# A change to a kernel

A Trainium2 kernel in Tile. Each change is traced through the code before it is run; then its result is given, and at the end why.

## The inputs

From the reference program:

~~~python
D_MODEL = 1024
BATCH = 1
SEQ = 512
DEPTH = 2
N_EVEN = (DEPTH + 1) // 2
N_ODD = DEPTH // 2
HG_HEADS = 4
HG_DK = 128
HG_DV = 128
HG_WIDTH = HG_HEADS * HG_DK
HG_CHUNK = 32
CV_CH = D_MODEL - HG_HEADS * HG_DV
CV_K = 31
IN_COLS = 4 * HG_WIDTH + 2 * CV_CH
POOL_WINDOWS = (2, 4, 8, 16)
POOL_GROUPS = len(POOL_WINDOWS)
POOL_CH = D_MODEL // POOL_GROUPS
MEM_LEN = 256
XA_HEADS = 4
XA_DH = D_MODEL // XA_HEADS
D_FF = -(-(8 * D_MODEL) // (3 * 256)) * 256
ALPHA = (2 * DEPTH) ** 0.25
BETA = (8 * DEPTH) ** -0.25
LN_EPS = 1e-5
RMS_EPS = 1e-6
N_A_LAYERS = DEPTH // 2
N_B_LAYERS = DEPTH - N_A_LAYERS
GLA_HEADS = 4
GLA_KEY_DIM = D_MODEL // 2
GLA_VAL_DIM = D_MODEL
GLA_HK = GLA_KEY_DIM // GLA_HEADS
GLA_HV = GLA_VAL_DIM // GLA_HEADS
GLA_GATE_RANK = 16
GLA_GATE_NORM = 16.0
GLA_CHUNK = 64
A_PROJ = 2 * GLA_KEY_DIM + 2 * GLA_VAL_DIM + GLA_GATE_RANK
SWA_HEAD_DIM = 64
SWA_Q_HEADS = D_MODEL // SWA_HEAD_DIM
SWA_GROUP = 8
SWA_KV_HEADS = SWA_Q_HEADS // SWA_GROUP
def setup_inputs(seed=0):
    out = dict(first_inputs(seed))
    for name, value in second_inputs(seed + 1).items():
        if name != "x":
            out[name + "_2"] = value
    return out
def setup_inputs(seed=0):
    import zlib
    import numpy as np
    out = dict(_drawn_inputs(seed))
    spreads = {}
    factors = {'lb_param': 4.502,
     'mem_ln_g': 8.0,
     'mem_ln_b': 3.469,
     'hg_norm_g': 8.0,
     'cv_b': 5.804,
     'cv_ln_g': 8.0,
     'cv_ln_b': 8.0,
     'pool_scale': 6.3,
     'a_onorm_2': 4.872,
     'kv_norm_2': 8.0,
     'b_sinks_2': 35.172,
     'ln_mlp_2': 3.784,
     'ln_final_2': 7.449}
    for name, (base, spread) in spreads.items():
        noise = np.random.default_rng([zlib.crc32(name.encode()), seed]).standard_normal(out[name].shape)
        drawn = base * np.exp(spread * noise) if base else spread * noise
        out[name] = __import__('jax').numpy.asarray(drawn.astype(out[name].dtype))
    for name, factor in factors.items():
        out[name] = (out[name] * factor).astype(out[name].dtype)
    return out
~~~

## The kernel

This version passes the check below. Parts that the changes do not touch are left out, as marked.

~~~python
from contextlib import ExitStack, contextmanager
import numpy as np
import concourse.bass as bass
import concourse.bacc as bacc
import concourse.tile as tile
from concourse import mybir
from concourse.bass_utils import run_bass_kernel_spmd
F32 = mybir.dt.float32
F32R = mybir.dt.float32r
I32 = mybir.dt.int32
AF = mybir.ActivationFunctionType
ALU = mybir.AluOpType
AX = mybir.AxisListType
ALPHA = 4.0 ** 0.25
LN_EPS = 1e-5
RMS_EPS = 1e-6
HG_SCALE_KEYS = 128
D_FF = 2816
IDENT = 0
TRI = 128
REV = 256
POOLR = 384
NCONST = 448
TRI_B = 448
REV_B = 576
NSHAPE = 704
EACH = ((0,), (1,), (2,), (3,))
HALVES = ((0, 1), (2, 3))
BIAS_W = 384
def shape_constants():
    c = np.zeros((128, NSHAPE), np.float32)
    i = np.arange(128)
    c[:, IDENT:IDENT + 128] = np.eye(128)
    for size, tri, rev in ((32, TRI, REV), (64, TRI_B, REV_B)):
        same = (i[:, None] // size) == (i[None, :] // size)
        c[:, tri:tri + 128] = same & (i[:, None] <= i[None, :])
        c[:, rev:rev + 128] = same & (i[:, None] > i[None, :])
    for g, w in enumerate((2, 4, 8, 16)):
        c[:, POOLR + 16 * g:POOLR + 16 * g + 16] = 1.0 / np.minimum(np.arange(1, 17), w)
    return c
def bucket_onehot():
    m = np.arange(BIAS_W)
    dist = 255 - m
    n = np.maximum(dist, 0)
    large = 16 + (np.log(np.maximum(n, 1) / 16) / np.log(128 / 16) * 16).astype(np.int32)
    bucket = np.where(n < 16, n, np.minimum(large, 31)).astype(np.int32)
    valid = (dist >= 0) & (dist < 128)
    c = np.zeros((33, BIAS_W), np.float32)
    c[bucket[valid], m[valid]] = 1.0
    c[32, ~valid] = 1.0
    return c
class Net:
    def __init__(self, tc, a, ctx):
        self.tc, self.nc, self.a = tc, tc.nc, a
        pool = lambda name, bufs, **kw: ctx.enter_context(tc.tile_pool(name=name, bufs=bufs, **kw))
        self.const = pool("const", 1)
        self.wp = pool("wp", 4)
        self.rawp = pool("rawp", 3)
        self.big = pool("big", 16)
        self.work = pool("work", 2)
# ... lines 61 to 65 left out
        self.consts = self.const.tile([128, NCONST], F32, name="consts")
        nc.sync.dma_start(self.consts, a["consts"][:, :NCONST])
        self.ident = self.consts[:, IDENT:IDENT + 128]
        self.half = self.const.tile([128, 8], F32, name="half")
        nc.gpsimd.memset(self.half, -0.5)
        self.r = []
        for t in range(4):
            self.r.append(self.const.tile([128, 1024], F32, name=f"r{t}"))
# ... lines 74 to 77 left out
    def later(self, by):
        p = self.tc.cur_priority
        self.tc.cur_priority = p + by
        yield
        self.tc.cur_priority = p
    def nm(self, s):
        self.n += 1
        return f"{s}_{self.n}"
    def slot(self, shape, dt=F32, name="s"):
        return self.big.tile(shape, dt, tag="big", name=self.nm(name))
    def wt(self, shape, tag, dt=F32, bufs=2):
        return self.work.tile(shape, dt, tag=tag, name=self.nm(tag), bufs=bufs)
    def st(self, shape, tag, bufs=3):
        return self.small.tile(shape, F32, tag=tag, name=self.nm(tag), bufs=bufs)
    def bank(self, shape):
        return self.mm.tile(shape, F32, tag="mm", name=self.nm("mm"))
    def xbank(self, shape):
        return self.aux.tile(shape, F32, tag="aux", name=self.nm("aux"))
    def bload(self, dst, ap):
        self.nc.gpsimd.dma_start(dst, ap.unsqueeze(0).broadcast_to(list(dst.shape)))
    def bcast(self, ap, tag, width):
        t = self.work.tile([128, width], F32, tag=tag, name=self.nm(tag), bufs=2)
        self.bload(t, ap)
        return t
    def bslot(self, ap):
        t = self.slot([128, 1024], name="gain")
        self.bload(t, ap)
        return t
    def tmp(self):
        return self.wt([128, 512], "tmp", bufs=3)
    def split(self, hi, lo, src):
        self.nc.scalar.activation(hi, src, AF.Copy)
        self.nc.vector.tensor_tensor(lo, src, hi.bitcast(F32), ALU.subtract)
    def chunk(self, W, c0, w=512, k0=0, nk=8, ahead=150, gain=None):
        nc = self.nc
        units = []
        with self.tc.high_priority(offset=ahead):
            for k in range(k0, k0 + nk, 2):
                raw = self.rawp.tile([128, 2, w], F32, tag="raw", name=self.nm("raw"))
                nc.sync.dma_start(
                    raw, W[k * 128:(k + 2) * 128, c0:c0 + w].rearrange("(k p) c -> p k c", p=128))
                u = self.wp.tile([128, 2, 2, w], F32R, tag="w", name=self.nm("w"))
                if gain is None:
                    self.split(u[:, 0], u[:, 1], raw)
                else:
                    for i in range(2):
                        g = gain[:, k + i:k + i + 1]
                        nc.scalar.activation(u[:, 0, i], raw[:, i], AF.Identity, scale=g)
                        nc.vector.scalar_tensor_tensor(u[:, 1, i], raw[:, i], g, u[:, 0, i].bitcast(F32),
                                                       ALU.mult, ALU.subtract)
                units.append(u)
        return units
    def mm3(self, ps, lh, ll, rh, rl, start, stop):
        nc = self.nc
        nc.tensor.matmul(ps, lh, rh, start=start, stop=False)
        nc.tensor.matmul(ps, lh, rl, start=False, stop=False)
        nc.tensor.matmul(ps, ll, rh, start=False, stop=stop)
    def lin_a(self, xT, W, c0, evac, w=512, halves=False, width=512, **kw):
        units = kw.pop("units", None) or self.chunk(W, c0, w, **kw)
        nf = w // 128
        spans = [(0, width // 2), (width // 2, width)] if halves else [(0, width)]
        for t0, t1 in spans:
            ps = [self.bank([128, t1 - t0]) for _ in range(nf)]
            for k in range(8):
                u = units[k // 2]
                xh, xl = xT(k)
                for f in range(nf):
                    sl = slice(f * 128, f * 128 + 128)
                    self.mm3(ps[f], u[:, 0, k % 2, sl], u[:, 1, k % 2, sl],
                             xh[:, t0:t1], xl[:, t0:t1], k == 0, k == 7)
            for f in range(nf):
                evac(f, ps[f], t0, t1)
    def mm_b(self, ps, tiles, xT, units, ks, nk):
        for k in ks:
            u = units[k // 2]
            xh, xl = xT(k)
            for i, t in enumerate(tiles):
                tk = slice(t * 128, t * 128 + 128)
                self.mm3(ps[i], xh[:, tk], xl[:, tk], u[:, 0, k % 2], u[:, 1, k % 2], k == 0, k == nk - 1)
    def lin_b(self, xT, W, c0, evac, w=512, k0=0, nk=8, groups=((0, 1, 2, 3),), **kw):
        units = self.chunk(W, c0, w, k0, nk, **kw)
        for tiles in groups:
            ps = [self.bank([128, w]) for _ in tiles]
            self.mm_b(ps, tiles, xT, units, range(nk), nk)
            for i, t in enumerate(tiles):
                evac(t, ps[i])
    def pair_view(self, hi, lo):
        return lambda k: (hi[k // 4][:, k % 4, :], lo[k // 4][:, k % 4, :])
    def new_xT(self, name="xT", n=2):
        hi = [self.slot([128, 4, 512], F32R, name + "h") for _ in range(n)]
        lo = [self.slot([128, 4, 512], F32R, name + "l") for _ in range(n)]
        return hi, lo
    def transpose4(self, src):
        ps = self.xbank([128, 4, 128])
        for j in range(4):
            self.nc.tensor.transpose(ps[:, j, :], src[:, j * 128:j * 128 + 128], self.ident)
        return ps
    def to_T(self, src, hi, lo, t, half):
        ps = self.transpose4(src)
        tk = slice(t * 128, t * 128 + 128)
        self.split(hi[half][:, :, tk], lo[half][:, :, tk], ps)
    def rstd(self, var, out, eps, scale=None):
        nc = self.nc
        n = out.shape[-1]
        if scale is None:
            nc.gpsimd.tensor_scalar(out, var, eps, None, ALU.add)
        else:
            nc.gpsimd.tensor_scalar(out, var, scale, eps, ALU.mult, ALU.add)
        nc.gpsimd.tensor_tensor(out, out, self.half[:, :n], ALU.pow)
    def ln_stats(self, parts, eps=LN_EPS):
        nc = self.nc
        st = self.st([128, len(parts), 6], "bn")
        for i, p in enumerate(parts):
            nc.vector.bn_stats(st[:, i, :], p)
        mv = self.st([128, 2], "mv")
        nc.vector.bn_aggr(mv, st)
        rs = self.st([128, 1], "rs")
        self.rstd(mv[:, 1:2], rs, eps)
        return mv, rs
    def ln_tile(self, x, g, b, dst=None):
        nc = self.nc
        dst = x if dst is None else dst
        mv, rs = self.ln_stats([x[:, :512], x[:, 512:]])
        nc.vector.scalar_tensor_tensor(dst, x, mv[:, 0:1], g, ALU.subtract, ALU.mult)
        nc.vector.scalar_tensor_tensor(dst, dst, rs[:, 0:1], b, ALU.mult, ALU.add)
    def resid(self, t, ps, c0, first=False):
        r = self.r[t][:, c0:c0 + 512]
        if first:
            self.nc.vector.scalar_tensor_tensor(r, r, ALPHA, ps, ALU.mult, ALU.add)
        else:
            self.nc.vector.tensor_tensor(r, r, ps, ALU.add)
    def hgrn_mixer(self):
        nc, a = self.nc, self.a
        W = a["ab_w_in"][0]
        hi, lo = self.new_xT()
        for t in range(4):
            for half in range(2):
                self.to_T(self.r[t][:, half * 512:half * 512 + 512], hi, lo, t, half)
        xT = self.pair_view(hi, lo)
        pack1 = self.slot([128, 4, 512], name="pack1")
        pack2 = self.slot([128, 4, 512], name="pack2")
        lb, om, hg, cg = (pack1[:, i, :] for i in range(4))
        cb = pack2[:, 2, :]
        cw, cwT = pack2[:, 3, 0:128], pack2[:, 3, 128:256]
        nc.gpsimd.dma_start(cw[0:124, :], a["cv_w"][0, :, 0, :].rearrange("j (c p) -> (j c) p", p=128))
        nc.gpsimd.dma_start(cw[124:128, :], a["cv_b"][0].rearrange("(c p) -> c p", p=128))
        cps = self.xbank([128, 128])
        nc.tensor.transpose(cps, cw, self.ident)
        nc.scalar.activation(cwT, cps, AF.Copy)
        u = self.slot([128, 4, 512], name="u")
        acc = self.slot([128, 4, 512], name="acc")
        def ev_gate(f, ps, t0, t1):
            nc.scalar.activation(u[:, f, t0:t1], ps, AF.Sigmoid)
        def ev_a(f, ps, t0, t1):
            nc.vector.tensor_tensor(u[:, f, t0:t1], u[:, f, t0:t1], ps, ALU.mult)
        self.lin_a(xT, W, 2560, ev_gate, halves=True, units=self.first)
        self.lin_a(xT, W, 2048, ev_a)
        lbr = self.slot([128, 3, 512], name="lbr")
        nc.gpsimd.dma_start(lbr, a["lb_param"].unsqueeze(0).broadcast_to([128, 3, 512]))
        nc.vector.tensor_tensor(om, lbr[:, 0], lbr[:, 1], ALU.max)
        nc.vector.tensor_tensor(om, om, lbr[:, 2], ALU.max)
        for i in range(3):
            nc.vector.tensor_tensor(lbr[:, i], lbr[:, i], om, ALU.subtract)
        nc.scalar.activation(lbr, lbr, AF.Exp)
        nc.vector.tensor_tensor(om, lbr[:, 0], lbr[:, 1], ALU.add)
        nc.vector.tensor_tensor(om, om, lbr[:, 2], ALU.add)
        nc.vector.reciprocal(om, om)
        nc.vector.tensor_tensor(lb, lbr[:, 0], om, ALU.mult)
        nc.vector.tensor_scalar(om, lb, -1.0, 1.0, ALU.mult, ALU.add)
        lf = self.slot([128, 4, 512], name="lf")
        kt = self.slot([128, 4, 512], name="kt")
        ke = self.slot([128, 4, 512], name="ke")
        def ev_f(t, ps):
            nc.scalar.activation(lf[:, t], ps, AF.Sigmoid)
            nc.scalar.activation(kt[:, t], ps, AF.Sigmoid, scale=-1.0)
            nc.vector.tensor_tensor(lf[:, t], lf[:, t], om, ALU.mult)
            nc.vector.tensor_tensor(lf[:, t], lf[:, t], lb, ALU.add)
            nc.vector.tensor_tensor(kt[:, t], kt[:, t], om, ALU.mult)
        self.lin_b(xT, W, 512, ev_f)
        for t in range(4):
            nc.scalar.activation(lf[:, t], lf[:, t], AF.Ln)
        with self.later(3000):
            self.conv(u, acc, cwT)
        qt = self.slot([128, 4, 512], name="qt")
        dec = pack2[:, 3, 256:320].rearrange("p (t h c) -> p t h c", t=4, h=4)
        for t in range(4):
            self.cums(t, lf[:, t], kt[:, t], ke[:, t], qt[:, t], dec[:, t], TRI, REV, 32)
        self.kv(0)
        self.lin_b(xT, W, 0, lambda t, ps: nc.vector.tensor_tensor(qt[:, t], qt[:, t], ps, ALU.mult))
        v = self.slot([128, 4, 512], name="v")
        self.lin_b(xT, W, 1024, lambda t, ps: nc.scalar.activation(v[:, t], ps, AF.Copy))
        g = self.slot([128, 4, 512], name="g")
        self.bload(hg, a["hg_norm_g"][0])
        def ev_g(t, ps):
            nc.scalar.activation(g[:, t], ps, AF.Silu)
            nc.gpsimd.tensor_tensor(g[:, t], g[:, t], hg, ALU.mult)
        self.masked = [pack2[:, i, :].rearrange("p (h t) -> p h t", h=4) for i in range(2)]
        nc.gpsimd.memset(pack2[:, 0:2, :], 0.0)
        col = lambda x: lambda t, h: x[:, t, h * 128:h * 128 + 128]
        self.recur(qt, kt, ke, col(v), dec, TRI, 32, 128, col(qt))
        self.lin_b(xT, W, 1536, ev_g)
        yh, yl = self.new_xT("yT")
        for t in range(4):
            nc.gpsimd.tensor_tensor(qt[:, t], qt[:, t], g[:, t], ALU.mult)
            self.to_T(qt[:, t, :], yh, yl, t, 0)
        self.bload(cg, a["cv_ln_g"][0])
        self.bload(cb, a["cv_ln_b"][0])
        for t in range(4):
            ps = self.xbank([128, 4, 128])
            for f in range(4):
                nc.tensor.transpose(ps[:, f, :], acc[:, f, t * 128:t * 128 + 128], self.ident)
            pf = ps.rearrange("p a b -> p (a b)")
            mv, rs = self.ln_stats([pf])
            cu = self.tmp()
            nc.vector.scalar_tensor_tensor(cu, pf, mv[:, 0:1], cg, ALU.subtract, ALU.mult)
            nc.vector.scalar_tensor_tensor(cu, cu, rs[:, 0:1], cb, ALU.mult, ALU.add)
            nc.scalar.activation(cu, cu, AF.Silu)
            self.to_T(cu, yh, yl, t, 1)
        lg, lb_ = self.gains("ln_mix", 0)
        yT = self.pair_view(yh, yl)
        Wo = a["ab_w_out"][0]
        self.lin_b(yT, Wo, 0, lambda t, ps: self.resid(t, ps, 0, True))
        self.lin_b(yT, Wo, 512, self.tail(512, True, (lg, lb_), self.next_split()), groups=EACH)
    def gains(self, name, l):
        return self.bcast(self.a[name + "_g"][l], "w4k", 1024), self.bcast(self.a[name + "_b"][l], "w4k", 1024)
    def tail(self, c0, first, norm, nxt):
        def ev(t, ps):
            self.resid(t, ps, c0, first)
            if norm is not None:
                self.ln_tile(self.r[t], *norm)
            nxt(t)
        return ev
    def next_split(self):
        hi, lo = self.hi, self.lo = self.new_xT()
        def nxt(t):
            for half in range(2):
                self.to_T(self.r[t][:, half * 512:half * 512 + 512], hi, lo, t, half)
        return nxt
    def next_raw(self):
        self.xraw = [self.slot([128, 4, 512], name="xraw") for _ in range(2)]
        def nxt(t):
            for half in range(2):
                ps = self.transpose4(self.r[t][:, half * 512:half * 512 + 512])
                self.nc.scalar.activation(self.xraw[half][:, :, t * 128:t * 128 + 128], ps, AF.Copy)
        return nxt
    def rms_scale(self, t):
        ss = self.st([128, 1], "ss1")
        sq = self.zbuf()
        self.nc.scalar.activation(sq, self.r[t], AF.Square, accum_out=ss)
        rs = self.st([128, 1], "rs")
        self.rstd(ss, rs, RMS_EPS, 1.0 / 1024)
        return rs, sq
    def zbuf(self):
        return self.slot([128, 1024], name="z")
    def next_rms(self, *gains):
        self.T = [self.new_xT() for _ in gains]
        self.hi, self.lo = self.T[0]
        def nxt(t):
            rs, z = self.rms_scale(t)
            for i, g in enumerate(gains):
                z = self.zbuf() if i else z
                self.nc.vector.scalar_tensor_tensor(z, self.r[t], rs, g, ALU.mult, ALU.mult)
                for half in range(2):
                    self.to_T(z[:, half * 512:half * 512 + 512], *self.T[i], t, half)
        return nxt
    def next_unit(self):
        hi, lo = self.hi, self.lo = self.new_xT()
        def nxt(t):
            rs, z = self.rms_scale(t)
            self.nc.vector.tensor_scalar(z, self.r[t], rs, None, ALU.mult)
            for half in range(2):
                self.to_T(z[:, half * 512:half * 512 + 512], hi, lo, t, half)
        return nxt
    def next_out(self, g, out):
        def nxt(t):
            rs, z = self.rms_scale(t)
            self.nc.vector.scalar_tensor_tensor(z, self.r[t], rs, g, ALU.mult, ALU.mult)
            self.nc.sync.dma_start(out[0, t * 128:(t + 1) * 128, :], z)
        return nxt
    def conv(self, u, acc, cwT):
        nc = self.nc
        for lag in range(31):
            for f in range(4):
                col = cwT[:, 4 * (30 - lag) + f:4 * (30 - lag) + f + 1]
                bias = cwT[:, 124 + f:125 + f]
                src, dst = u[:, f, :512 - lag], acc[:, f, lag:]
                if lag == 0:
                    (nc.gpsimd if f == 3 else nc.vector).tensor_scalar(dst, src, col, bias, ALU.mult, ALU.add)
                elif f == 3:
                    p = self.wt([128, 512], "conv", bufs=1)[:, lag:]
                    nc.scalar.activation(p, src, AF.Identity, scale=col)
                    nc.gpsimd.tensor_tensor(dst, dst, p, ALU.add)
                else:
                    nc.vector.scalar_tensor_tensor(dst, src, col, dst, ALU.mult, ALU.add)
    def cums(self, t, lf, kt, ke, qt, dec, tri, rev, size, scale=1.0):
        nc = self.nc
        pb = self.xbank([128, 512])
        nc.tensor.matmul(pb, self.consts[:, tri:tri + 128], lf, start=True, stop=True)
        pr = self.xbank([128, 512])
        nc.tensor.matmul(pr, self.consts[:, rev:rev + 128], lf, start=True, stop=True)
        nc.scalar.activation(qt, pb, AF.Exp, scale=scale)
        nc.scalar.activation(ke, pr, AF.Exp, scale=scale)
        nc.vector.tensor_tensor(ke, ke, kt, ALU.mult)
        nc.scalar.activation(lf, pb, AF.Exp, scale=-scale)
        nc.vector.tensor_tensor(kt, kt, lf, ALU.mult)
        pd = self.transpose4(qt)
        nc.vector.tensor_copy(dec, pd[:, :, size - 1::size])
    def recur(self, qt, kt, ke, vh, dec, tri, size, dv, out):
        states = {}
        def intra(t):
            states[t] = self.advance(t, qt, kt, ke, vh, dec, states.get(t - 1), tri, size, dv)
            return states[t]
        self.staged(range(4), intra, lambda t, got: self.readout(t, got, states.get(t - 1), vh, size, dv, out))
    def advance(self, t, qt, kt, ke, vh, dec, before, tri, size, dv):
        nc = self.nc
        nch = 128 // size
        ps = self.transpose4(qt[:, t, :])
        qT = self.tmp().rearrange("p (h t) -> p h t", h=4)
        nc.scalar.activation(qT, ps, AF.Copy)
        ps = self.transpose4(kt[:, t, :])
        kT = self.tmp().rearrange("p (h t) -> p h t", h=4)
        nc.scalar.activation(kT, ps, AF.Copy)
        sc = self.xbank([128, 4, 128])
        for h in range(4):
            nc.tensor.matmul(sc[:, h, :], kT[:, h, :], qT[:, h, :], start=True, stop=True)
        P = self.masked[t % 2]
        mask = self.consts[:, tri:tri + 128].bitcast(I32).unsqueeze(1).broadcast_to([128, 4, 128])
        nc.vector.copy_predicated(P, mask, sc)
        new = self.slot([128, nch, 4, dv], name="S")
        per = 512 // dv
# ... lines 408 to 435 left out
                starts += [new[:, c, h, :] for c in range(nch - 1)]
                nc.tensor.matmul(o, P[:, h, :], vh(t, h), start=True, stop=False)
                for c in range(nch):
                    rows = slice(c * size, c * size + size)
                    nc.tensor.matmul(o[rows, :], qT[:, h, rows], starts[c], start=False, stop=True)
            ss = self.st([128, per], "ss")
            sq = self.wt([128, 512], "conv", bufs=1)[:, :dv]
            for h in range(h0, h0 + per):
                nc.scalar.activation(sq, po[:, h - h0, :], AF.Square, accum_out=ss[:, h - h0:h - h0 + 1])
            rs = self.st([128, per], "rso")
            self.rstd(ss, rs, RMS_EPS, 1.0 / dv)
            for h in range(h0, h0 + per):
                nc.scalar.activation(out(t, h), po[:, h - h0, :], AF.Identity, scale=rs[:, h - h0:h - h0 + 1])
    def mem_norm(self):
        nc, a = self.nc, self.a
        g = self.bcast(a["mem_ln_g"], "w4k", 1024)
        b = self.bcast(a["mem_ln_b"], "w4k", 1024)
        m = self.slot([128, 2, 1024], name="mem")
        nc.sync.dma_start(m, a["mem"][0].rearrange("(t p) c -> p t c", p=128))
        memT = self.slot([128, 8, 256], name="memT")
        for t in range(2):
            self.ln_tile(m[:, t, :], g, b)
            for half in range(2):
                ps = self.transpose4(m[:, t, half * 512:half * 512 + 512])
                nc.scalar.activation(memT[:, half * 4:half * 4 + 4, t * 128:t * 128 + 128], ps, AF.Copy)
        nc.sync.dma_start(a["memT"], memT)
        return memT
    def kv(self, l):
        nc, a = self.nc, self.a
        if l == 0:
            memT = self.mem_norm()
        else:
            memT = self.slot([128, 8, 256], name="memT")
            nc.sync.dma_start(memT, a["memT"])
        mh = self.slot([128, 8, 256], F32R, "mh")
        ml = self.slot([128, 8, 256], F32R, "ml")
        self.split(mh, ml, memT)
        self.K = self.slot([128, 8, 256], name="K")
        self.V = self.slot([128, 2, 1024], name="V")
        mT = lambda k: (mh[:, k, :], ml[:, k, :])
        K, V = self.K, self.V
        for c in range(2):
            self.lin_a(mT, a["xa_wk"][l], c * 512,
                       lambda f, ps, t0, t1: nc.scalar.activation(K[:, c * 4 + f, :], ps, AF.Copy), width=256)
        for c in range(2):
            self.lin_b(mT, a["xa_wv"][l], c * 512,
                       lambda t, ps: nc.scalar.activation(V[:, t, c * 512:c * 512 + 512], ps, AF.Copy), groups=((0, 1),))
    def cross(self, l):
        nc, a = self.nc, self.a
        xT = self.pair_view(self.hi, self.lo)
        qh, ql = self.new_xT("q")
        Kh = self.slot([128, 8, 256], F32R, "Kh")
        Kl = self.slot([128, 8, 256], F32R, "Kl")
        Vh = self.slot([128, 2, 1024], F32R, "Vh")
        Vl = self.slot([128, 2, 1024], F32R, "Vl")
        self.split(Kh, Kl, self.K)
        self.split(Vh, Vl, self.V)
        def q_proj(c):
            def ev_q(f, ps, t0, t1):
                self.split(qh[c][:, f, t0:t1], ql[c][:, f, t0:t1], ps)
            self.lin_a(xT, a["xa_wq"][l], c * 512, ev_q, halves=(c == 0))
        def probs(c):
            ph = self.slot([128, 2, 2, 512], F32R, "ph")
            pl = self.slot([128, 2, 2, 512], F32R, "pl")
            def soft(t):
                tk = slice(t * 128, t * 128 + 128)
                sc = self.xbank([128, 2, 256])
                for j in range(2):
                    for d in range(2):
                        self.mm3(sc[:, j, :], qh[c][:, 2 * j + d, tk], ql[c][:, 2 * j + d, tk],
                                 Kh[:, 4 * c + 2 * j + d, :], Kl[:, 4 * c + 2 * j + d, :], d == 0, d == 1)
                mx = self.st([128, 2], "mx")
                nc.vector.reduce_max(mx, sc, axis=AX.X)
                nc.vector.tensor_scalar(mx, mx, -1.0 / 16, None, ALU.mult)
                e = self.tmp().rearrange("p (j m) -> p j m", j=2)
                sm = self.st([128, 2], "sm")
                for j in range(2):
                    nc.scalar.activation(e[:, j, :], sc[:, j, :], AF.Exp, bias=mx[:, j:j + 1], scale=1.0 / 16,
                                         accum_out=sm[:, j:j + 1])
                nc.vector.reciprocal(sm, sm)
                for j in range(2):
                    nc.vector.tensor_scalar(e[:, j, :], e[:, j, :], sm[:, j:j + 1], None, ALU.mult)
                return e
            def turn(t, e):
                tk = slice(t * 128, t * 128 + 128)
                ps = self.transpose4(e.rearrange("p a b -> p (a b)"))
                self.split(ph[:, :, :, tk], pl[:, :, :, tk], ps.rearrange("p (j m) t -> p j m t", j=2))
            self.staged(range(4), soft, turn)
            return ph, pl
        oh, ol = [None] * 2, [None] * 2
        def apply(c, ph, pl):
            oh[c] = self.slot([128, 4, 512], F32R, "oh")
            ol[c] = self.slot([128, 4, 512], F32R, "ol")
            for j in range(2):
                for d in range(2):
                    ps = self.bank([128, 512])
                    col = slice((2 * c + j) * 256 + d * 128, (2 * c + j) * 256 + d * 128 + 128)
                    for mt in range(2):
                        self.mm3(ps, Vh[:, mt, col], Vl[:, mt, col], ph[:, j, mt, :], pl[:, j, mt, :],
                                 mt == 0, mt == 1)
                    self.split(oh[c][:, 2 * j + d, :], ol[c][:, 2 * j + d, :], ps)
        q_proj(0)
        p0 = probs(0)
        q_proj(1)
        p1 = probs(1)
        apply(0, *p0)
        self.out_proj(a["xa_wo"][l], oh, ol, lambda: apply(1, *p1), True, self.gains("ln_xa", l), self.next_split)
    def staged(self, units, first, second):
        prev = None
        for u in units:
            got = first(u)
            if prev is not None:
                second(*prev)
            prev = (u, got)
        second(*prev)
    def out_proj(self, W, oh, ol, between, first, norm, nxt):
        oT = self.pair_view(oh, ol)
        units = self.chunk(W, 0)
        ps = [self.bank([128, 512]) for _ in range(4)]
        self.mm_b(ps, range(4), oT, units, range(4), 8)
        between()
        self.mm_b(ps, range(4), oT, units, range(4, 8), 8)
        for t in range(4):
            self.resid(t, ps[t], 0, first)
        self.lin_b(oT, W, 512, self.tail(512, first, norm, nxt()), groups=EACH)
    def pool_mixer(self):
        nc, a = self.nc, self.a
        ph, pl = self.new_xT("pool")
        sc = self.slot([128, 2, 512], name="psc").rearrange("p a b -> p (a b)")
        self.bload(sc, a["pool_scale"][0])
        units = []
        with self.tc.high_priority(offset=150):
            for g in range(4):
                raw = self.rawp.tile([128, 2, 256], F32, tag="raw", name=self.nm("raw"))
                nc.sync.dma_start(raw, a["pool_w"][0, g].rearrange("(k p) c -> p k c", p=128))
                u = self.wp.tile([128, 2, 2, 256], F32R, tag="w", name=self.nm("w"))
                nc.vector.tensor_tensor(raw, raw, sc[:, g * 256:g * 256 + 256].unsqueeze(1).broadcast_to([128, 2, 256]),
                                        ALU.mult)
                self.split(u[:, 0], u[:, 1], raw)
                units.append(u)
        for g, w in enumerate((2, 4, 8, 16)):
            x = self.xraw[g // 2][:, 2 * (g % 2):2 * (g % 2) + 2, :]
            buf = self.slot([128, 2, 2, 512], name="win")
            cur, lag, i = x, 1, 0
            while lag < w:
                nxt = buf[:, i]
                nc.gpsimd.tensor_copy(nxt[:, :, :lag], cur[:, :, :lag])
                (nc.gpsimd if g < 2 else nc.vector).tensor_tensor(nxt[:, :, lag:], cur[:, :, lag:], cur[:, :, :512 - lag], ALU.add)
                cur, lag, i = nxt, lag * 2, 1 - i
            head = self.tmp()[:, :32].rearrange("p (a b) -> p a b", a=2)
            rec = self.consts[:, POOLR + 16 * g:POOLR + 16 * g + 16].unsqueeze(1).broadcast_to([128, 2, 16])
            nc.gpsimd.tensor_tensor(head, cur[:, :, :16], rec, ALU.mult)
            nc.vector.scalar_tensor_tensor(cur, cur, 1.0 / w, x, ALU.mult, ALU.subtract)
            nc.gpsimd.tensor_tensor(cur[:, :, :16], head, x[:, :, :16], ALU.subtract)
            f = slice(2 * (g % 2), 2 * (g % 2) + 2)
            self.split(ph[g // 2][:, f, :], pl[g // 2][:, f, :], cur)
        lg, lb = self.gains("ln_mix", 1)
        ev = self.tail(512, True, (lg, lb), self.next_split())
        for t in range(4):
            tk = slice(t * 128, t * 128 + 128)
            for c in range(2):
                ps = self.bank([128, 2, 256])
                for j in range(2):
                    for k in range(2):
                        u = units[2 * c + j]
                        self.mm3(ps[:, j, :], ph[c][:, 2 * j + k, tk], pl[c][:, 2 * j + k, tk],
                                 u[:, 0, k], u[:, 1, k], k == 0, k == 1)
                y = ps.rearrange("p a b -> p (a b)")
                if c == 0:
                    self.resid(t, y, 0, True)
                else:
                    ev(t, y)
    def ffn(self, l, nxt):
        nc, a = self.nc, self.a
        xT = self.pair_view(self.hi, self.lo)
        lg, lb = self.gains("ln_ffn", l)
        first = True
        for b0, bw in ((0, 1024), (1024, 1024), (2048, 768)):
            nch = -(-bw // 512)
            hh, hl = self.new_xT("hid", nch)
            for c in range(nch):
                w = min(512, bw - c * 512)
                sg = self.slot([128, 4, 512], name="sg")
                self.lin_a(xT, a["ffn_wg"][l], b0 + c * 512,
                           lambda f, ps, t0, t1: nc.scalar.activation(sg[:, f, t0:t1], ps, AF.Silu),
                           w=w, halves=(first and c == 0))
                def ev_up(f, ps, t0, t1):
                    s = sg[:, f, t0:t1]
                    nc.vector.tensor_tensor(s, s, ps, ALU.mult)
                    self.split(hh[c][:, f, t0:t1], hl[c][:, f, t0:t1], s)
                self.lin_a(xT, a["ffn_wu"][l], b0 + c * 512, ev_up, w=w)
            hT = self.pair_view(hh, hl)
            last = b0 + bw == D_FF
            kw = dict(k0=b0 // 128, nk=bw // 128)
            f0 = first
            self.lin_b(hT, a["ffn_wd"][l], 0, lambda t, ps: self.resid(t, ps, 0, f0), **kw)
            if last:
                self.lin_b(hT, a["ffn_wd"][l], 512, self.tail(512, f0, (lg, lb), nxt()), groups=EACH, **kw)
            else:
                self.lin_b(hT, a["ffn_wd"][l], 512, lambda t, ps: self.resid(t, ps, 512, f0), **kw)
            first = False
    def gla(self):
        nc, a = self.nc, self.a
        W = a["a_w_in_2"][0]
        xT = self.pair_view(self.hi, self.lo)
        nc.gpsimd.dma_start(self.consts[:, TRI:TRI + 256], a["consts"][:, TRI_B:TRI_B + 256])
        pack = self.slot([128, 4, 512], name="pack")
        wg = pack[:32, 2, :]
        glT = pack[:32, 3, :]
        raw = self.rawp.tile([128, 8, 16], F32, tag="raw", name=self.nm("raw"))
        nc.gpsimd.dma_start(raw, W[:, 3072:3088].rearrange("(k p) c -> p k c", p=128))
        wz = self.slot([128, 2, 8, 128], F32R, "wz")
        nc.gpsimd.memset(wz.bitcast(F32), 0.0)
        self.split(wz[:, 0, :, :16], wz[:, 1, :, :16], raw)
        nc.gpsimd.memset(wg, 0.0)
        nc.gpsimd.memset(glT, 1.0)
        nc.gpsimd.dma_start(wg[0:16, :], a["a_w_gk2_2"][0])
        nc.gpsimd.dma_start(wg[16:17, :], a["a_b_gk_2"])
        for t0 in (0, 256):
            ps = self.bank([128, 256])
            for k in range(8):
                xh, xl = xT(k)
                self.mm3(ps, wz[:, 0, k], wz[:, 1, k], xh[:, t0:t0 + 256], xl[:, t0:t0 + 256], k == 0, k == 7)
            nc.scalar.activation(glT[:16, t0:t0 + 256], ps[:16, :], AF.Copy)
        lf = self.slot([128, 4, 512], name="lf")
        for t in range(4):
            ps = self.xbank([128, 512])
# ... lines 663 to 665 left out
            nc.scalar.activation(e, e, AF.Exp, scale=-1.0)
            nc.scalar.activation(e, e, AF.Ln, bias=1.0)
            nc.vector.scalar_tensor_tensor(lf[:, t], ps, 0.0, e, ALU.min, ALU.subtract)
        kt = self.slot([128, 4, 512], name="kt")
        ke = self.slot([128, 4, 512], name="ke")
        qt = self.slot([128, 4, 512], name="qt")
        dec = self.consts[:, POOLR:POOLR + 32].rearrange("p (t h c) -> p t h c", t=4, h=4)
        self.lin_b(xT, W, 512, lambda t, ps: nc.scalar.activation(kt[:, t], ps, AF.Copy), groups=HALVES)
        for t in range(4):
            self.cums(t, lf[:, t], kt[:, t], ke[:, t], qt[:, t], dec[:, t], TRI, REV, 64, scale=1.0 / 16)
        self.lin_b(xT, W, 0, lambda t, ps: nc.vector.scalar_tensor_tensor(
            qt[:, t], ps, 128.0 ** -0.5, qt[:, t], ALU.mult, ALU.mult))
        v = [self.slot([128, 4, 512], name="v") for _ in range(2)]
        for c in range(2):
            self.lin_b(xT, W, 1024 + 512 * c, lambda t, ps: nc.scalar.activation(v[c][:, t], ps, AF.Copy))
        on = self.bcast(a["a_onorm_2"][0], "w4k", 256)
        self.masked = [pack[:, i, :].rearrange("p (h t) -> p h t", h=4) for i in range(2)]
        nc.gpsimd.memset(pack[:, 0:2, :], 0.0)
        vh = lambda t, h: v[h // 2][:, t, (h % 2) * 256:(h % 2) * 256 + 256]
        self.recur(qt, kt, ke, vh, dec, TRI, 64, 256, vh)
        g = [self.slot([128, 4, 512], name="g") for _ in range(2)]
        for c in range(2):
            def ev_g(t, ps):
                nc.scalar.activation(g[c][:, t], ps, AF.Silu)
                gv = g[c][:, t].rearrange("p (h d) -> p h d", h=2)
                nc.gpsimd.tensor_tensor(gv, gv, on.unsqueeze(1).broadcast_to([128, 2, 256]), ALU.mult)
            self.lin_b(xT, W, 2048 + 512 * c, ev_g)
        yh, yl = self.new_xT("yT")
        for c in range(2):
# ... lines 695 to 698 left out
        Wo = a["a_w_out_2"][0]
        self.lin_b(yT, Wo, 0, lambda t, ps: self.resid(t, ps, 0))
        nxt = self.next_rms(self.bslot(a["ln_mlp_2"][0]))
        self.lin_b(yT, Wo, 512, self.tail(512, False, None, nxt), groups=EACH)
    def mlp(self, l, nxt):
        nc, a = self.nc, self.a
        xT = self.pair_view(self.hi, self.lo)
        for b in range(4):
            hh, hl = self.new_xT("hid")
            for c in range(2):
                def ev_up(f, ps, t0, t1):
                    u = self.tmp()[:, :t1 - t0]
                    nc.scalar.activation(u, ps, AF.Relu)
                    nc.vector.tensor_tensor(u, u, u, ALU.mult)
                    self.split(hh[c][:, f, t0:t1], hl[c][:, f, t0:t1], u)
                self.lin_a(xT, a["w_up_2"][l], b * 1024 + c * 512, ev_up, halves=(b == 0 and c == 0))
            hT = self.pair_view(hh, hl)
            kw = dict(k0=b * 8, nk=8)
            self.lin_b(hT, a["w_down_2"][l], 0, lambda t, ps: self.resid(t, ps, 0), **kw)
            if b == 3:
                self.lin_b(hT, a["w_down_2"][l], 512, self.tail(512, False, None, nxt()), groups=EACH, **kw)
            else:
                self.lin_b(hT, a["w_down_2"][l], 512, lambda t, ps: self.resid(t, ps, 512), **kw)
    def rel_bias(self):
        nc, a = self.nc, self.a
# ... lines 724 to 728 left out
        ps = self.xbank([16, BIAS_W])
# ... lines 730 to 734 left out
    def swa(self):
        nc, a = self.nc, self.a
        xT = self.pair_view(self.hi, self.lo)
# ... lines 738 to 742 left out
        for j in range(2):
            for e in range(2):
                nc.gpsimd.dma_start(sink[:, j, e, :], a["b_sinks_2"][0, 8 * j + e:8 * j + 8:2].unsqueeze(0).broadcast_to([128, 4]))
        nc.vector.tensor_scalar(nsink, sink, -1.0, None, ALU.mult)
        kd = self.slot([128, 4, 2, 2, 64], name="kd")
# ... lines 748 to 750 left out
        def ev_kv(t, ps):
            pk = ps[:, 0:128].rearrange("p (j d) -> p j d", j=2)
            for e in range(2):
                nc.scalar.activation(kd[:, t, :, e, :], pk, AF.Copy)
            self.split(vz[0][:, t, :, 64:128], vz[1][:, t, :, 64:128],
                       ps[:, 128:256].rearrange("p (j d) -> p j d", j=2))
        self.lin_b(xT, a["w_kv_2"], 0, ev_kv, w=256, groups=HALVES, gain=gk)
        K = self.slot([128, 2, 2, 512], F32R, "K")
        for j in range(2):
            ps = self.xbank([128, 4, 128])
            for t in range(4):
                nc.tensor.transpose(ps[:, t, :], kd[:, t, j].rearrange("p e d -> p (e d)"), self.ident)
            self.split(K[:, j, 0, :], K[:, j, 1, :], ps.rearrange("p t q -> p (t q)"))
        qh, ql = [None] * 2, [None] * 2
        oh, ol = [None] * 2, [None] * 2
        def q_proj(j):
            qh[j] = self.slot([128, 4, 512], F32R, "qh")
            ql[j] = self.slot([128, 4, 512], F32R, "ql")
            self.lin_a(xT, a["b_w_q_2"][0], 512 * j, lambda f, ps, t0, t1: self.split(
                qh[j][:, f, t0:t1], ql[j][:, f, t0:t1], ps), gain=gq)
        def attend(j):
            bias = self.load_bias(j)
            oh[j] = self.slot([128, 4, 512], F32R, "oh")
            ol[j] = self.slot([128, 4, 512], F32R, "ol")
            self.swa_heads(j, qh[j], ql[j], K, vz, bias, sink, nsink, oh[j], ol[j])
# ... lines 776 to 778 left out
        q_proj(1)
        with self.later(-60):
            attend(1)
        Wo = a["b_w_out_2"][0]
        self.out_proj(Wo, oh, ol, lambda: None, False, None,
                      lambda: self.next_rms(self.bslot(a["ln_mlp_2"][1])))
    def load_bias(self, j):
        rep = self.a["rep"]
        bias = self.slot([128, 2, 4, 256], name="bias")
        for e in range(2):
            src = bass.AP(rep.tensor, rep.offset + (8 * j + e) * 128 * BIAS_W + 127,
                          [[BIAS_W - 1, 128], [2 * 128 * BIAS_W, 4], [1, 256]])
            self.nc.gpsimd.dma_start(bias[:, e], src)
        return bias
    def swa_heads(self, j, qh, ql, K, vz, bias, sink, nsink, oh, ol):
        nc = self.nc
        po = {}
        def keys(t):
            k0 = max(t - 1, 0) * 128
            return (k0, 0, 256) if t else (k0, 128, 128)
# ... lines 799 to 825 left out
        def apply(u, s):
# ... lines 827 to 831 left out
            for kt in range(nk):
                ps = self.xbank([128, 4, 128])
                for i in range(4):
                    nc.tensor.transpose(ps[:, i, :], s[:, i, kt * 128:kt * 128 + 128], self.ident)
                self.split(p[:, 0, kt], p[:, 1, kt], ps)
            if e == 0:
                po[t] = self.bank([128, 4, 128])
            c = slice(64, 192) if e == 0 else slice(0, 128)
            for kt in range(nk):
                kb = k0 // 128 + kt
                self.mm3(po[t], vz[0][:, kb, j, c], vz[1][:, kb, j, c], p[:, 0, kt], p[:, 1, kt],
                         kt == 0 and e == 0, kt == nk - 1 and e == 1)
            if e == 1:
                self.split(oh[:, :, tk], ol[:, :, tk], po[t])
        self.staged([(t, e) for t in range(4) for e in range(2)], soft, apply)
def body(tc, a, out, stop=None):
    nc = tc.nc
    a = dict(a)
    a["rv"] = nc.dram_tensor("rv", (16, BIAS_W), F32, kind="Internal").ap()
    a["rep"] = nc.dram_tensor("rep", (16, 128, BIAS_W), F32, kind="Internal").ap()
    a["memT"] = nc.dram_tensor("memT", (128, 8, 256), F32, kind="Internal").ap()
    with ExitStack() as ctx:
        net = Net(tc, a, ctx)
        def dump():
            for t in range(4):
                nc.sync.dma_start(out[0, t * 128:(t + 1) * 128, :], net.r[t])
        net.hgrn_mixer()
        if stop == "mix0":
            return dump()
        net.cross(0)
        if stop == "xa0":
            return dump()
        net.ffn(0, net.next_raw)
        if stop == "ffn0":
            return dump()
        net.pool_mixer()
        net.kv(1)
        if stop == "mix1":
            return dump()
        net.cross(1)
        if stop == "xa1":
            return dump()
        net.ffn(1, lambda: net.next_rms(net.bslot(a["ln_mix_2"][0])))
        if stop == "ffn1":
            return dump()
        net.gla()
        if stop == "gla":
            return dump()
        net.mlp(0, net.next_unit)
        if stop == "mlp0":
            return dump()
        net.rel_bias()
        net.swa()
        if stop == "swa":
            return dump()
        net.mlp(1, lambda: net.next_out(net.bslot(a["ln_final_2"]), out))
_INS = [
    "x", "mem", "lb_param", "mem_ln_g", "mem_ln_b", "ab_w_in", "hg_norm_g", "cv_w", "cv_b", "cv_ln_g", "cv_ln_b",
    "ab_w_out", "pool_w", "pool_scale", "ln_mix_g", "ln_mix_b", "xa_wq", "xa_wk", "xa_wv", "xa_wo", "ln_xa_g",
    "ln_xa_b", "ffn_wg", "ffn_wu", "ffn_wd", "ln_ffn_g", "ln_ffn_b", "a_w_in_2", "a_w_gk2_2", "a_b_gk_2",
    "a_onorm_2", "a_w_out_2", "kv_norm_2", "w_kv_2", "b_w_q_2", "b_sinks_2", "b_w_out_2", "rel_table_2",
    "ln_mix_2", "ln_mlp_2", "w_up_2", "w_down_2", "ln_final_2",
]
def kernel(**inputs):
    nc = bacc.Bacc("TRN2", target_bir_lowering=False, num_devices=1)
    arrays = {name: np.ascontiguousarray(inputs[name]) for name in _INS}
    arrays["consts"] = shape_constants()
    arrays["onehot"] = bucket_onehot()
    aps = {name: nc.dram_tensor(f"in_{name}", v.shape, mybir.dt.from_np(v.dtype), kind="ExternalInput").ap()
           for name, v in arrays.items()}
    out = nc.dram_tensor("out_y", (1, 512, 1024), F32, kind="ExternalOutput").ap()
    with tile.TileContext(nc) as tc:
        body(tc, aps, out)
    r = run_bass_kernel_spmd(nc, [{f"in_{name}": v for name, v in arrays.items()}], core_ids=[0])
    return r.results[0]["out_y"]
~~~

## The check

Each version is built for the chip and then run in the instruction-level simulator with its race detector on. The run must end, and the outputs must be finite and agree with the reference within bounds. A version can fail by a data race, a semaphore race, a deadlock, NaN or inf, wrong values, a read of memory that it has not written, or a refusal by the build. The simulator fills memory that was never written with NaN and refuses most reads of bytes that still belong to an earlier tile. Tile gives a tile its slot at its first write; tiles of one tag take their slots in the order in which the code first writes them, while other ready work may be reordered; a deadlock over slots is found when the kernel is built. The race detector takes semaphore waits and drains, with what follows from them, as order. Queue order serves between TensorE's matmuls and transposes, except in the row-tile case below; on another engine it does not order a compute instruction's write after an earlier compute instruction's read, whatever the distance. It also counts as data races, when nothing orders them, two engines on one PSUM bank and 32-partition quadrant, reads included; two matmuls from different row tiles of one tiling mode into one bank and quadrant; and two Pool instructions in which different Q7 cores both read or both write the same 16 partitions, the cores being counted from each operand's start partition. A wait on an engine's compute instruction covers its earlier compute instructions. Most reads of SBUF or PSUM bytes last written under another tensor's name are refused, padding included.

## Change 1, to the kernel above

~~~diff
--- before.py
+++ after.py
@@ -232,6 +232,7 @@
             nc.vector.tensor_tensor(u[:, f, t0:t1], u[:, f, t0:t1], ps, ALU.mult)
         self.lin_a(xT, W, 2560, ev_gate, halves=True, units=self.first)
         self.lin_a(xT, W, 2048, ev_a)
+        mT = self.mem_T(0)
         lbr = self.slot([128, 3, 512], name="lbr")
         nc.gpsimd.dma_start(lbr, a["lb_param"].unsqueeze(0).broadcast_to([128, 3, 512]))
         nc.vector.tensor_tensor(om, lbr[:, 0], lbr[:, 1], ALU.max)
@@ -254,18 +255,18 @@
             nc.vector.tensor_tensor(lf[:, t], lf[:, t], lb, ALU.add)
             nc.vector.tensor_tensor(kt[:, t], kt[:, t], om, ALU.mult)
         self.lin_b(xT, W, 512, ev_f)
-        for t in range(4):
-            nc.scalar.activation(lf[:, t], lf[:, t], AF.Ln)
+        v = self.slot([128, 4, 512], name="v")
+        self.lin_b(xT, W, 1024, lambda t, ps: nc.scalar.activation(v[:, t], ps, AF.Copy))
+        nc.scalar.activation(lf, lf, AF.Ln)
         with self.later(3000):
             self.conv(u, acc, cwT)
         qt = self.slot([128, 4, 512], name="qt")
         dec = pack2[:, 3, 256:320].rearrange("p (t h c) -> p t h c", t=4, h=4)
         for t in range(4):
             self.cums(t, lf[:, t], kt[:, t], ke[:, t], qt[:, t], dec[:, t], TRI, REV, 32)
-        self.kv(0)
         self.lin_b(xT, W, 0, lambda t, ps: nc.vector.tensor_tensor(qt[:, t], qt[:, t], ps, ALU.mult))
-        v = self.slot([128, 4, 512], name="v")
-        self.lin_b(xT, W, 1024, lambda t, ps: nc.scalar.activation(v[:, t], ps, AF.Copy))
+        self.kv_k(0, mT)
+        self.kv_v(0, mT)
         g = self.slot([128, 4, 512], name="g")
         self.bload(hg, a["hg_norm_g"][0])
         def ev_g(t, ps):
@@ -460,7 +461,7 @@
                 nc.scalar.activation(memT[:, half * 4:half * 4 + 4, t * 128:t * 128 + 128], ps, AF.Copy)
         nc.sync.dma_start(a["memT"], memT)
         return memT
-    def kv(self, l):
+    def mem_T(self, l):
         nc, a = self.nc, self.a
         if l == 0:
             memT = self.mem_norm()
@@ -470,16 +471,17 @@
         mh = self.slot([128, 8, 256], F32R, "mh")
         ml = self.slot([128, 8, 256], F32R, "ml")
         self.split(mh, ml, memT)
-        self.K = self.slot([128, 8, 256], name="K")
-        self.V = self.slot([128, 2, 1024], name="V")
-        mT = lambda k: (mh[:, k, :], ml[:, k, :])
-        K, V = self.K, self.V
+        return lambda k: (mh[:, k, :], ml[:, k, :])
+    def kv_k(self, l, mT):
+        K = self.K = self.slot([128, 8, 256], name="K")
         for c in range(2):
-            self.lin_a(mT, a["xa_wk"][l], c * 512,
-                       lambda f, ps, t0, t1: nc.scalar.activation(K[:, c * 4 + f, :], ps, AF.Copy), width=256)
+            self.lin_a(mT, self.a["xa_wk"][l], c * 512, lambda f, ps, t0, t1: self.nc.scalar.activation(
+                K[:, c * 4 + f, :], ps, AF.Copy), width=256)
+    def kv_v(self, l, mT):
+        V = self.V = self.slot([128, 2, 1024], name="V")
         for c in range(2):
-            self.lin_b(mT, a["xa_wv"][l], c * 512,
-                       lambda t, ps: nc.scalar.activation(V[:, t, c * 512:c * 512 + 512], ps, AF.Copy), groups=((0, 1),))
+            self.lin_b(mT, self.a["xa_wv"][l], c * 512, lambda t, ps: self.nc.scalar.activation(
+                V[:, t, c * 512:c * 512 + 512], ps, AF.Copy), groups=((0, 1),))
     def cross(self, l):
         nc, a = self.nc, self.a
         xT = self.pair_view(self.hi, self.lo)
@@ -563,16 +565,6 @@
         ph, pl = self.new_xT("pool")
         sc = self.slot([128, 2, 512], name="psc").rearrange("p a b -> p (a b)")
         self.bload(sc, a["pool_scale"][0])
-        units = []
-        with self.tc.high_priority(offset=150):
-            for g in range(4):
-                raw = self.rawp.tile([128, 2, 256], F32, tag="raw", name=self.nm("raw"))
-                nc.sync.dma_start(raw, a["pool_w"][0, g].rearrange("(k p) c -> p k c", p=128))
-                u = self.wp.tile([128, 2, 2, 256], F32R, tag="w", name=self.nm("w"))
-                nc.vector.tensor_tensor(raw, raw, sc[:, g * 256:g * 256 + 256].unsqueeze(1).broadcast_to([128, 2, 256]),
-                                        ALU.mult)
-                self.split(u[:, 0], u[:, 1], raw)
-                units.append(u)
         for g, w in enumerate((2, 4, 8, 16)):
             x = self.xraw[g // 2][:, 2 * (g % 2):2 * (g % 2) + 2, :]
             buf = self.slot([128, 2, 2, 512], name="win")
@@ -589,6 +581,18 @@
             nc.gpsimd.tensor_tensor(cur[:, :, :16], head, x[:, :, :16], ALU.subtract)
             f = slice(2 * (g % 2), 2 * (g % 2) + 2)
             self.split(ph[g // 2][:, f, :], pl[g // 2][:, f, :], cur)
+        mT = self.mem_T(1)
+        self.kv_k(1, mT)
+        units = []
+        with self.tc.high_priority(offset=150):
+            for g in range(4):
+                raw = self.rawp.tile([128, 2, 256], F32, tag="raw", name=self.nm("raw"))
+                nc.sync.dma_start(raw, a["pool_w"][0, g].rearrange("(k p) c -> p k c", p=128))
+                u = self.wp.tile([128, 2, 2, 256], F32R, tag="w", name=self.nm("w"))
+                nc.vector.tensor_tensor(raw, raw, sc[:, g * 256:g * 256 + 256].unsqueeze(1).broadcast_to([128, 2, 256]),
+                                        ALU.mult)
+                self.split(u[:, 0], u[:, 1], raw)
+                units.append(u)
         lg, lb = self.gains("ln_mix", 1)
         ev = self.tail(512, True, (lg, lb), self.next_split())
         for t in range(4):
@@ -605,6 +609,7 @@
                     self.resid(t, y, 0, True)
                 else:
                     ev(t, y)
+        self.kv_v(1, mT)
     def ffn(self, l, nxt):
         nc, a = self.nc, self.a
         xT = self.pair_view(self.hi, self.lo)
@@ -865,7 +870,6 @@
         if stop == "ffn0":
             return dump()
         net.pool_mixer()
-        net.kv(1)
         if stop == "mix1":
             return dump()
         net.cross(1)
~~~

### Trace

1. The diff, hunk by hunk.
 - `hgrn_mixer`: `mT = self.mem_T(0)` is added after `ev_a`. Big-tag tiles m, memT, mh, ml; w4k gains; aux banks.
 - `hgrn_mixer`: v's slot and its `lin_b` at column 1024 move ahead of Ln. The four Ln calls become one over `lf`. `kv(0)` is replaced by `kv_k` and `kv_v` after the q projection.
 - `kv` is split into `mem_T`, `kv_k`, `kv_v`; same shapes and columns.
 - `pool_mixer`: the `units` block (4 tiles of tag w, 4 of tag raw) moves below the window loop, after `mem_T(1)` and `kv_k(1)`. `kv_v(1)` ends the mixer.
 - `body`: `net.kv(1)` is removed.

2. Names. `mem_T` returns a lambda over `mh`, `ml`; both are local to that call and are written by `self.split(mh, ml, memT)` before it returns. `kv_k` sets `K = self.K = ...`, and `kv_v` sets `V = self.V = ...`; `cross` reads exactly `self.K` and `self.V`. `nc` is no longer a local in the new methods, and they use `self.nc` and `self.a`. No printed caller of `kv` remains. Left-out lines (`__init__`, part of `advance`, `readout`, `gla`, `rel_bias`, `swa`, `swa_heads`) are not judged.

3. K and V contents. `lin_a` with width 256: nf = 4, banks [128,256]; trip c=0, f=0 writes K[:,0,:], c=1, f=3 writes K[:,7,:]. All eight rows are covered. The lambda reads `c` late, but `lin_a` calls `evac` inside the same trip, so `c` is current. `lin_b` for V: tiles 0 and 1, c=0 columns 0–511, c=1 columns 512–1023. All 2048 elements are written before `cross` reads V.

4. The merged `nc.scalar.activation(lf, lf, AF.Ln)`. Is it legal and does it see full data? The operand is [128,4,512] in SBUF, 2048 elements per partition, within ScalarE's 64K free limit in the Trainium skill's ScalarE page. Input and output are the same bytes at the same elements. `ev_f` writes lf[:,0] to lf[:,3] by Sigmoid, then two VectorE operations each, and the tracked dependency of the one Ln covers all of them. `cums` reads slices afterwards. Each element gets Ln exactly once, so the values hold.

5. Big-tag slots in `hgrn_mixer`, 16 in all, in first-write order. hi and lo take 4, pack2 is 5 (the cw DMA), u is 6. Then m 7, memT 8, mh 9, ml 10. m goes free after its transposes; memT after the split and the DMA to `a["memT"]`. lbr would be 11 even with neither freed, and pack1 (first written as `om`) 12. lbr is freed once lb is computed. Once m, memT and lbr are out, 9 are held: xT 4, pack2, u, mh, ml, pack1. lf and kt bring 11, v 12, acc (first written by conv) 13, qt 14, ke 15, K 16. V would be the 17th.

6. lf's last uses are in `cums`: `activation(lf, pb, Exp)`, which writes it, and `tensor_tensor(kt, kt, lf)`, its last read. Those depend on Ln, the aux banks and kt, none on V. So lf is freed and V is 16th, even with u still held. Conv also needs only u, acc, cwT and its own `conv` slot, so u can be freed independently too.

7. Recurrence. After the K and V projections mh and ml leave. With lf and u out, the held tiles are xT 4, pack1, pack2, acc, kt, ke, v, qt, K, V = 13. `staged` runs advance(1) before readout(0); at advance(2), S0 and S1 may still be wanted by readout(1), so S0, S1, S2 make 16. At S3, readout(1) has been issued and S0 can go. At S2 u must have been freed: conv's release needs no S tile. The `conv` tag has one buffer, shared by conv's `p` and readout's `sq`; conv's tiles come first in code and need nothing from the readout. The total closes at exactly 16. The previous arrangement had the same 13 plus 3 here, and the count above stands without that comparison.

8. After recurrence: g is first written in `ev_g`, when S tiles, kt, ke and v are leaving, so 11 or fewer are held. yh and yl add 4 with xT still possibly live: xT 4, pack1, pack2, acc, qt, K, V, g = 11, plus 4 = 15. `next_split` then adds 4 as yT's predecessors (xT, g, qt, acc, packs) are gone. Fits.

9. Weight tiles, tag w, 4 buffers. Each `chunk` of nk=8 takes all 4. In `pool_mixer`, would `units` held across another chunk lock? The four unit tiles are now written after `kv_k(1)`'s two chunks and read in the final t loop; between them come `gains`, `tail`, `next_split`, the matmuls and their `resid` and `ev` calls, none of which calls `chunk`. `kv_v(1)` comes after the last unit use. Had `units` stayed above `kv_k`, all four slots would be held while a chunk wanted one; the move avoids precisely this. Prefetch by priority keeps tag order, so a later chunk cannot take a slot ahead of the units.

10. `sc` (psc) lifetime. It is now read late, by `tensor_tensor(raw, raw, sc...)`. The tile is written by `bload` first and stays held until its last reader. Big slots: xraw 2, sc, up to 4 windows, ph 2, pl 2 = 11; then with xraw and windows gone 5, memT 6, mh and ml 8, K 9, next_split 13, V 14. Below 16. The raw tag: three buffers, each raw is freed by its split before the fourth needs one.

11. DRAM `memT`: `mem_norm` stores it in layer 0; `mem_T(1)` loads it a whole layer later. The Trainium skill's DMA page says queues do not order a dependent DMA, so a semaphore wait is needed; Tile tracks the write and read of that tensor and emits the wait. K and V of layer 0 are new tiles each call, so `kv_k(1)` does not overwrite anything `cross(0)` reads.

12. w4k (two buffers): mem_norm's g and b are last read in `ln_tile`, then `gains("ln_mix", 0)` takes both. In pool_mixer `mem_T(1)` uses none. Small statistics come through the same tracked tags. PSUM: K, V and v use mm banks, at most 4 per group, each evacuated without waiting on a later group; memory transposes use aux and are copied out at once. `mm3` starts at k == 0 and stops at k == 7, one accumulation group per bank, so no other group's start clears its bits.

13. Neighbours. On ScalarE the single Ln and v's Copy evacuations do not need each other, so no cycle arises between them. On Pool the moved compute work is `rstd` at partition 0 over all 128 partitions, so each Q7 core stays on its own 16. No wait belonged to the removed block beyond those Tile derives anew from the accesses.

14. Weighing. The riskiest new access is V's first write while mh, ml, v, qt, ke and K are all held; it closes by lf's last read in `cums`, `nc.vector.tensor_tensor(kt, kt, lf, ALU.mult)`. The next is tag w around `units`, closed by `kv_v(1, mT)` standing after the t loop. No fault was found; the forecast is a pass.

Verdict before the run: it passes the check (chance of passing: 91 in 100).

### Result

The version passed the check.

## Why change 1 passed

A near version deadlocked:

~~~text
DeadlockException: Deadlock detected!
Tile w_766_6057 (needed by I-6058, InstActivation from kernel.py::109) is waiting for a slot of tag 'w' of pool 'wp' (bufs=4); all of that tag's slots are held by w_746_5978, w_748_5984, w_750_5990, w_752_5996.
Tile raw_771_6070 (needed by I-6071, InstDMACopy from kernel.py::117) is waiting for a slot of tag 'raw' of pool 'rawp' (bufs=3); all of that tag's slots are held by raw_765_6055, raw_767_6060, raw_769_6065.
Tile w4k_930_7322 (needed by I-7323, InstDMACopy from kernel.py::97) is waiting for a slot of tag 'w4k' of pool 'work' (bufs=2); all of that tag's slots are held by w4k_789_6303, w4k_790_6305.
[cut]
~~~

From that version to this one:

~~~diff
--- before.py
+++ after.py
@@ -566,14 +566,4 @@
         sc = self.slot([128, 2, 512], name="psc").rearrange("p a b -> p (a b)")
         self.bload(sc, a["pool_scale"][0])
-        units = []
-        with self.tc.high_priority(offset=150):
-            for g in range(4):
-                raw = self.rawp.tile([128, 2, 256], F32, tag="raw", name=self.nm("raw"))
-                nc.sync.dma_start(raw, a["pool_w"][0, g].rearrange("(k p) c -> p k c", p=128))
-                u = self.wp.tile([128, 2, 2, 256], F32R, tag="w", name=self.nm("w"))
-                nc.vector.tensor_tensor(raw, raw, sc[:, g * 256:g * 256 + 256].unsqueeze(1).broadcast_to([128, 2, 256]),
-                                        ALU.mult)
-                self.split(u[:, 0], u[:, 1], raw)
-                units.append(u)
         for g, w in enumerate((2, 4, 8, 16)):
             x = self.xraw[g // 2][:, 2 * (g % 2):2 * (g % 2) + 2, :]
@@ -594,4 +584,14 @@
         mT = self.mem_T(1)
         self.kv_k(1, mT)
+        units = []
+        with self.tc.high_priority(offset=150):
+            for g in range(4):
+                raw = self.rawp.tile([128, 2, 256], F32, tag="raw", name=self.nm("raw"))
+                nc.sync.dma_start(raw, a["pool_w"][0, g].rearrange("(k p) c -> p k c", p=128))
+                u = self.wp.tile([128, 2, 2, 256], F32R, tag="w", name=self.nm("w"))
+                nc.vector.tensor_tensor(raw, raw, sc[:, g * 256:g * 256 + 256].unsqueeze(1).broadcast_to([128, 2, 256]),
+                                        ALU.mult)
+                self.split(u[:, 0], u[:, 1], raw)
+                units.append(u)
         lg, lb = self.gains("ln_mix", 1)
         ev = self.tail(512, True, (lg, lb), self.next_split())
~~~

The riskiest place is `pool_mixer`: four `u` tiles fill tag `w` (`bufs=4`), and `self.kv_k(1, mT)` calls `chunk`, which needs that tag too. In this version `units = []` and its loop stand after `kv_k`. Both its chunks are consumed and freed first, and the units are then read in the t loop with no chunk between. `self.kv_v(1, mT)` follows that loop.

The near version built the units before the window loop. Its message shows `w_766_6057` waiting on `w_746_5978`, `w_748_5984`, `w_750_5990` and `w_752_5996`. The counter in `nm` identifies them: the units' loop takes a `raw` and a `w` number in turn (745 to 752), the window loop takes eight (753 to 760), `memT`, `mh`, `ml` and `K` take 761 to 764, and `kv_k`'s first chunk begins with `raw_765` and `w_766`. The units' last readers are the `mm3` calls of the t loop, whose `self.bank` tiles share tag `mm` with `kv_k`'s. Tiles of one tag are first written in code order, so those banks come after `kv_k`'s, which cannot fill without `w_766`. That closes the cycle.

The three held `raw` tiles are the first loads of that chunk, and `raw_765` is the source of `w_766`. By the same count the two held `w4k` tiles, 789 and 790, are the `ln_mix` gains, held until the stalled tail runs. The rule of first writes is the stated Tile rule; the held slots come from the message.

On a chip. No chip run of this version is shown, and a pass in the simulator leaves that open.

The trace in hindsight. The forecast was right. Step 9 decided it: it said that units above `kv_k` would hold all four `w` slots while a chunk wanted one, which is what the near version's message shows. It left out why the units' readers could not run first: their `mm` banks follow `kv_k`'s. Step 14 put V's slot first and, for tag `w`, named only `kv_v(1, mT)`; the near diff moves the units below `kv_k`, which is the tested protection. Step 2 is false in one detail that does not affect the result: `mem_T` still has `nc` as a local, and only `kv_k` and `kv_v` use `self.nc` and `self.a` directly. Steps 7 and 8 count state tiles whose handling is partly left out in `advance` and `readout`. The pass settles that the `big` slots suffice at build and that the merged `Ln` and the DRAM `memT` reload pass in the simulator.

To carry over. When a projection is moved between the building and the last use of weight tiles held across code, count that tag's slots against the projection's chunks, and check whether the held tiles' readers need PSUM tiles that come later in their own tag's order.
